# A change to a kernel

A Trainium2 kernel in raw Bass. Each change is traced through the code before it is run; then its result is given, and at the end why.

## The inputs

From the reference program:

~~~python
D_MODEL = 1024
BATCH = 1
SEQ = 1024
DEPTH = 2
DEC_BATCH = 8
DEC_SEQ = 1
PAST_LEN = 8192
PAGE_SIZE = 128
N_EVEN = (DEPTH + 1) // 2
N_ODD = DEPTH // 2
HG_H = 4
HG_DK = 128
HG_DV = D_MODEL // 2 // HG_H
NSA_H = 8
NSA_DH = D_MODEL // 2 // NSA_H
NSA_KV = 2
NSA_R = NSA_H // NSA_KV
NSA_BLK = 64
NSA_TOPK = 16
NSA_WINDOW = 512
NSA_CMP_HID = NSA_DH
NSA_QB = 128
NSA_Q = NSA_H * NSA_DH
GLA_H = 4
GLA_DK = D_MODEL // 2 // GLA_H
GLA_DV = D_MODEL // GLA_H
GLA_RANK = 16
GLA_TAU = 16.0
CHUNK = 32
D_FF = ((-(-8 * D_MODEL // 3) + 255) // 256) * 256
EPS = 1e-6
NEG = -1e30
TINY = 1e-30
HG_W = 2 * HG_H * HG_DK + 2 * HG_H * HG_DV
NSA_W = NSA_Q + 6 * NSA_KV * NSA_DH + 3 * NSA_H
EVEN_W = HG_W + NSA_W
EVEN_OUT = HG_H * HG_DV + NSA_H * NSA_DH
ODD_W = 2 * GLA_H * GLA_DK + 2 * GLA_H * GLA_DV + GLA_RANK
ODD_OUT = GLA_H * GLA_DV
kernel_name = 'hybrid_hgrn2_nsa_gla_decoder_step'
~~~

The reference program's inputs, by name, type and shape:

~~~text
x_prompt: float32 [1, 1024, 1024]
x_sample: float32 [8, 1, 1024]
cache_nsa_kv: float32 [1, 640, 128, 4, 2, 64]
cache_win_kv: float32 [1, 8, 512, 2, 2, 64]
state_hgrn: float32 [1, 8, 4, 128, 128]
state_gla: float32 [1, 8, 4, 128, 256]
page_table: int32 [8, 64]
w_in_even: float32 [1, 1024, 3352]
hg_lb_logits: float32 [2, 512]
hg_norm: float32 [1, 128]
nsa_cmp_pos: float32 [1, 2, 64, 64]
nsa_cmp_w1: float32 [1, 2, 4096, 64]
nsa_cmp_w2: float32 [1, 2, 64, 64]
w_out_even: float32 [1, 1024, 1024]
w_in_odd: float32 [1, 1024, 3088]
gla_wa2: float32 [1, 16, 512]
gla_ba: float32 [1, 512]
gla_norm: float32 [1, 256]
w_out_odd: float32 [1, 1024, 1024]
norm_mix: float32 [2, 1024]
norm_ffn: float32 [2, 1024]
norm_final: float32 [1024]
ffn_w13: float32 [2, 1024, 5632]
ffn_w2: float32 [2, 2816, 1024]
~~~

## The kernel

This version passes the check below. Parts that the changes do not touch are left out, as marked.

~~~python
from contextlib import ExitStack, contextmanager
import numpy as np
import concourse.bass as bass
from concourse import mybir
F32 = mybir.dt.float32
I32 = mybir.dt.int32
ALU = mybir.AluOpType
ACT = mybir.ActivationFunctionType
AX_X = mybir.AxisListType.X
ds = bass.ds
P = 128
DM = 1024
KT = DM // P
SEQ = 1024
NB = 8
# ... lines 16 to 18 left out
QT = SEQ // P
# ... lines 20 to 34 left out
HEADS = 4
# ... lines 36 to 40 left out
class Tally:
    def __init__(self, sem):
        self.sem, self.n, self.reg, self.start, self.per = sem, 0, None, 0, 0
# ... lines 44 to 53 left out
    def chain(self, eng, ins):
        self.up(ins)
# ... lines 56 to 61 stand in the diff
    def sem(name):
# ... lines 63 to 69 stand in the diff
    n = int(np.prod(shape))
# ... lines 71 to 75 left out
def alloc(nc, ctx, m):
    def sb(name, shape, dt=F32):
        return ctx.enter_context(nc.sbuf_tensor(name, shape, dt))
# ... lines 79 to 85 left out
    m.LB = sb("LB", [P, 2, HEADS])
# ... lines 87 to 90 left out
    m.PS = ctx.enter_context(nc.psum_tensor("PS", [P, 8, 512], F32))
# ... lines 92 to 94 left out
    m.w_in = [ctx.enter_context(nc.semaphore(f"w_in{i}")) for i in range(2)]
    m.acc_ready = [ctx.enter_context(nc.semaphore(f"acc_ready{i}")) for i in range(3)]
    m.acc_free = [ctx.enter_context(nc.semaphore(f"acc_free{i}")) for i in range(3)]
    m.pool = Tally(ctx.enter_context(nc.semaphore("pool_step")))
    m.act = Tally(ctx.enter_context(nc.semaphore("act_step")))
    m.dve = Tally(ctx.enter_context(nc.semaphore("dve_step")))
    m.t = 2
def load_tile(sp, m, off, src, kt, i=0, per=0):
    t = m.t + off
    sp.wait_ge(m.acc_ready[2], i * per + t - 1)
    sp.dma_start(m.WR[:, t % 2, 0:kt * P], src).then_inc(m.w_in[t % 2], 16)
# ... lines 106 to 119 left out
def setup(nc, m, d):
    with nc.semaphore("x_in") as x_in, nc.Block() as block:
# ... lines 122 to 165 left out
    with (nc.semaphore("sq_ready") as sq_ready, nc.semaphore("sq_added") as sq_added,
          nc.semaphore("ss_ready") as ss_ready, nc.semaphore("std_ready") as std_ready, nc.Block() as block):
# ... lines 168 to 289 left out
def lower_bounds(nc, m, d):
# ... lines 291 to 293 left out
    with nc.semaphore("logits_in") as logits_in, nc.semaphore("exp_ready") as exp_ready, nc.Block() as block:
# ... lines 295 to 307 left out
        after = t.n - 4
# ... lines 309 to 331 left out
def linear_attention(nc, m, d, gla):
    V = GV if gla else P
    VT = V // P
# ... lines 335 to 337 left out
    states_in, states_out, state_p = (d["gla_in"], d["gla_s"], d["gla_p"]) if gla else (d["hg_in"], d["hg_s"], d["hg_p"])
# ... lines 339 to 344 left out
    qT, kT, fT = take(TOK), take(TOK), None if gla else take(TOK)
    vT, gT = take(VT, TOK), take(VT, TOK)
# ... lines 347 to 356 left out
    GN = take(VT)
# ... lines 358 to 361 left out
    NBG = 1024 // V
    NG = NB // NBG
    S0 = X0[:, 0:1024].rearrange("p (b v) -> p b v", b=NBG)
    WA = X0[0:RANK + 1, 1024:1024 + HEADS * P]
# ... lines 366 to 371 left out
    CF = m.cum[:].rearrange("p a b -> p (a b)")
# ... lines 373 to 379 stand in the diff
        fs_ready = sem("fs_ready")
        wah_ready = sem("wah_ready")
        z_ready = sem("z_ready")
        ls_step = sem("ls_step")
        ln_step = sem("ln_step")
        nat_ready = sem("nat_ready")
        nat_read = sem("nat_read")
        smp_turned = sem("smp_turned")
        smp_step = sem("smp_step")
        sums_ready = sem("sums_ready")
        ex_ready = sem("ex_ready")
        qs_ready = sem("qs_ready")
        ks_ready = sem("ks_ready")
        a_ready = sem("a_ready")
        am_ready = sem("am_ready")
        as_ready = sem("as_ready")
        kt_ready = sem("kt_ready")
        kn_ready = sem("kn_ready")
        u_ready = sem("u_ready")
        s_ready = sem("s_ready")
        o_ready = sem("o_ready")
        o_read = sem("o_read")
        st_in = sem("st_in")
        st_out = sem("st_out")
        outer_ready = sem("outer_ready")
        st_ready = sem("st_ready")
        st_used = sem("st_used")
        sq_ready = sem("sq_ready")
        on_step = sem("on_step")
# ... lines 409 to 415 stand in the diff
                sp.dma_start(WA, d["wa2"]).then_inc(small_in, 16)
            sp.dma_start(GN, d["gla_gain"] if gla else d["hg_gain"]).then_inc(small_in, 16)
# ... lines 418 to 434 stand in the diff
        @block.tensor
        def _(pe):
            def turn(out, in_):
# ... lines 438 to 485 stand in the diff
                for c in range(QT):
                    if c + 1 < QT:
# ... lines 488 to 523 stand in the diff
                        else:
                            mm = turn(m.PS[:, 6 + n % 2, 0:P], ON[:, QT, v * P:(v + 1) * P])
                        mm.then_inc(turn_ready, 1)
        @block.scalar
        def _(act):
            def evac(off, dst, func, scale=1.0):
                for c, cols in CHUNKS:
# ... lines 531 to 578 stand in the diff
                    if c + 1 < QT:
# ... lines 580 to 605 stand in the diff
            def bc(x, *shape):
# ... lines 607 to 644 stand in the diff
                queries(0)
# ... lines 646 to 679 stand in the diff
                                                 in0=m.PS[:, 6 + n % 2:7 + n % 2, 0:t1 - t0], scalar=GN[:, v:v + 1],
                                                 in1=gT[:, v:v + 1, t0:t1], op0=ALU.mult, op1=ALU.mult)\
                           .then_inc(turn_read, 1)
    m.t += HEADS * NTL
# ... lines 684 to 717 left out
def prepare_attention(nc, m, d):
    NT = m.NT
    with (nc.semaphore("w_cmp_in") as w_cmp_in, nc.semaphore("z_ready") as z_ready,
          nc.semaphore("h_sum") as h_sum, nc.semaphore("h_ready") as h_ready,
          nc.semaphore("c_sum") as c_sum, nc.semaphore("c_read") as c_read,
          nc.semaphore("rows_out") as rows_out, nc.semaphore("v_turned") as v_turned, nc.semaphore("g_turned") as g_turned, nc.Block() as block):
# ... lines 724 to 774 left out
        def _(pe):
# ... lines 776 to 789 left out
            pe.wait_ge(h_ready, 2)
# ... lines 791 to 797 left out
            mm.then_inc(c_sum, 1)
# ... lines 799 to 801 left out
            mm.then_inc(c_sum, 1)
        @block.scalar
        def _(act):
            for kv in range(2):
                act.wait_ge(h_sum, kv + 1)
                act.activation(m.HC[:, kv], m.PS[0:DH, kv, 0:G * PBLK], ACT.Silu).then_inc(h_ready, 1)
# ... lines 808 to 811 left out
def attention(nc, m, d):
    assert PBLK <= TOPK
    NT, SS, PT, VN = m.NT, m.SS, m.PT, m.VN
    STEPS = [(g, kind, i) for g in range(G) for kind in range(2) for i in range(QT)]
    NS = len(STEPS)
    first_key = [0 if kind == 0 else max(0, i - WIN // P) for g, kind, i in STEPS]
    ntile = [i + 1 - f for (g, kind, i), f in zip(STEPS, first_key)]
    ngroup = [-(-n // 4) for n in ntile]
    before = np.cumsum([0] + ngroup).tolist()
    NGR = before[-1]
# ... lines 822 to 828 stand in the diff
        cp_step = sem("cp_step")
        cexp_ready = sem("cexp_ready")
        cpt_ready = sem("cpt_ready")
        cpt_read = sem("cpt_read")
        co_ready = sem("co_ready")
        co_read = sem("co_read")
        qk_ready = sem("qk_ready")
        s_ready = sem("s_ready")
        p_ready = sem("p_ready")
        pt_ready = sem("pt_ready")
        pt_read = sem("pt_read")
        pv_ready = sem("pv_ready")
        gr_ready = sem("gr_ready")
        coef_ready = sem("coef_ready")
        o_added = sem("o_added")
# ... lines 844 to 850 stand in the diff
                def scores(s):
# ... lines 852 to 890 stand in the diff
                        mm = pe.transpose(m.PS[0:DH, 4 + b, i % 4 * P:(i % 4 + 1) * P],
# ... lines 892 to 902 stand in the diff
                    turn_probs(s)
# ... lines 904 to 910 stand in the diff
                    mm.then_inc(ot_ready, 1)
        @block.scalar
# ... lines 913 to 931 stand in the diff
                for s in range(NS):
                    if s + 1 < NS:
# ... lines 934 to 947 stand in the diff
        def _(dve):
# ... lines 949 to 954 left out
            def cbc(x):
# ... lines 956 to 963 stand in the diff
                    bias = m.AS[:, g, SEQ - n:SEQ] if kind == 0 else m.AW[:, g, WIN + P - n:WIN + P]
                    dve.tensor_tensor_reduce(SS[:, s % 2, 0:n], sbank(s)[:, 0:n], bias, -1.0, 3e38, ALU.add, ALU.min,
# ... lines 966 to 1006 stand in the diff
                       .then_inc(co_read, 1)
# ... lines 1008 to 1024 stand in the diff
                score(0)
                score_waits(1)
                dve.tensor_copy(m.GR2, m.GR[:, :, 1:3]).then_inc(gr_ready, 1)
                score(1)
                for s in range(NS):
                    g, kind, i = STEPS[s]
# ... lines 1031 to 1038 stand in the diff
                        add(s - 1)
                add(NS - 1)
# ... lines 1041 to 1043 left out
def sample_memory(m):
# ... lines 1045 to 1095 left out
    m.OT = carve(W, 4356, (ROWS,), 0, DH)
# ... lines 1097 to 1103 stand in the diff
        gx_ready = sem("gx_ready")
# ... lines 1105 to 1107 left out
        pt_ready = sem("pt_ready")
        block = ctx.enter_context(nc.Block())
# ... lines 1110 to 1162 left out
        def _(dve):
# ... lines 1164 to 1207 left out
                                           v_new, ALU.mult))
# ... lines 1209 to 1215 stand in the diff
        h_sum = sem("h_sum")
# ... lines 1217 to 1241 stand in the diff
                                   start=(j == 0), stop=(j == 31))
# ... lines 1243 to 1257 stand in the diff
                        mm = pe.matmul(m.PS[u * DH:(u + 1) * DH, 5, g * DH:(g + 1) * DH], m.HS[:, u, 1, g],
                                       m.W2C[:, 1], start=True, stop=True)
# ... lines 1260 to 1281 stand in the diff
                                    m.PS[u * DH:(u + 1) * DH, 5, 0:P].rearrange("p (a b) -> p a b", b=DH))\
                       .then_inc(c_read, 1)
# ... lines 1284 to 1290 stand in the diff
        imp_sum, imp_ready = sem("imp_sum"), sem("imp_ready")
# ... lines 1292 to 1299 left out
        pt_ready, pt_read = sem("pt_ready"), sem("pt_read")
        pg_ready = sem("pg_ready")
        o_ready, ot_ready, place_ready = sem("o_ready"), sem("ot_ready"), sem("place_ready")
        block = ctx.enter_context(nc.Block())
# ... lines 1304 to 1316 left out
        def _(pe):
# ... lines 1318 to 1320 left out
            mm.then_inc(cs_ready, 1)
# ... lines 1322 to 1467 left out
        linear_attention(nc, m, d, gla=False)
# ... lines 1469 to 1473 left out
        linear_attention(nc, m, d, gla=True)
# ... lines 1475 to 1587 left out
~~~

## The check

Each version is built for the chip and then run in the instruction-level simulator with its race detector on. The run must end, and the outputs must be finite and agree with the reference within bounds. A version can fail by a data race, a semaphore race, a deadlock, NaN or inf, wrong values, a read of memory that it has not written, or a refusal by the build. The simulator fills memory that was never written with NaN and refuses most reads of bytes that still belong to an earlier tile. The race detector takes semaphore waits and drains, with what follows from them, as order. Queue order serves between TensorE's matmuls and transposes, except in the row-tile case below; on another engine it does not order a compute instruction's write after an earlier compute instruction's read, whatever the distance. It also counts as data races, when nothing orders them, two engines on one PSUM bank and 32-partition quadrant, reads included; two matmuls from different row tiles of one tiling mode into one bank and quadrant; and two Pool instructions in which different Q7 cores both read or both write the same 16 partitions, the cores being counted from each operand's start partition. A wait on an engine's compute instruction covers its earlier compute instructions. Most reads of SBUF or PSUM bytes last written under another tensor's name are refused, padding included.

## Change 1, to the kernel above

~~~diff
--- before.py
+++ after.py
@@ -56,6 +56,14 @@
         eng.wait_ge(self.sem, self.now())
 class Memory:
     pass
+ONE = 1
+@contextmanager
+def started(nc, sems):
+    for sem in sems:
+        nc.gpsimd.sem_inc(sem, ONE)
+    nc.all_engine_barrier()
+    with nc.Block() as block:
+        yield block
 @contextmanager
 def phase(nc, label):
     sems = []
@@ -63,7 +71,7 @@
         sems.append(nc.alloc_semaphore(f"{label}_{name}"))
         return sems[-1]
     with ExitStack() as ctx:
-        yield ctx, sem
+        yield ctx, sem, sems
     nc.clear_and_free_semaphores(sems)
     nc.all_engine_barrier()
 def carve(t, off, shape, p0=0, p1=P):
@@ -373,7 +381,7 @@
     b_x, b_y = m.PS[:, 3:6].rearrange("p a b -> p (a b)"), m.PS[:, 6:8].rearrange("p a b -> p (a b)")
     NLN = 0 if gla else 2
     NNAT = NLN + 2 * VT
-    with phase(nc, "gla" if gla else "hgrn") as (ctx, sem):
+    with phase(nc, "gla" if gla else "hgrn") as (ctx, sem, sems):
         small_in = sem("small_in")
         kf_ready = sem("kf_ready")
         lf_ready = sem("lf_ready")
@@ -409,7 +417,7 @@
         turn_ready = sem("turn_ready")
         turn_read = sem("turn_read")
         pst_out = sem("pst_out")
-        block = ctx.enter_context(nc.Block())
+        block = ctx.enter_context(started(nc, sems))
         @block.sync
         def _(sp):
             if gla:
@@ -418,17 +426,17 @@
             with sp.Fori(0, HEADS) as h:
                 for u in range(NTL):
                     load_tile(sp, m, u, w[ds(h * NTL + (woff + u), 1)], KT, h, NTL)
-            sp.wait_ge(st_out, HEADS * NG * 16)
-            sp.wait_ge(pst_out, HEADS * 16)
+            sp.wait_ge(st_out, HEADS * NG * 16 + ONE)
+            sp.wait_ge(pst_out, HEADS * 16 + ONE)
         @block.gpsimd
         def _(pool):
             with pool.Fori(0, HEADS) as h:
                 for c in range(QT):
-                    pool.wait_ge(ex_ready, h * QT + c + 1)
+                    pool.wait_ge(ex_ready, h * QT + c + 1 + ONE)
                     evac_wait(pool, m, 1, h, NTL)
                     if not gla:
-                        pool.wait_ge(kf_ready, h * 2 + 2)
-                    pool.wait_ge(u_ready, h * QT + max(c - 1, 0))
+                        pool.wait_ge(kf_ready, h * 2 + 2 + ONE)
+                    pool.wait_ge(u_ready, h * QT + max(c - 1, 0) + ONE)
                     pool.tensor_tensor(KS[:, c % 2], EX[:, 1:LEVELS + 2],
                                        kT[:, c * P:(c + 1) * P].unsqueeze(1).to_broadcast([P, LEVELS + 1, P]),
                                        ALU.mult).then_inc(ks_ready, 1)
@@ -438,48 +446,48 @@
                 n = in_.shape[0]
                 return pe.transpose(out, in_, m.ident[0:n, 0:n])
             with pe.Fori(0, HEADS) as h:
-                pe.wait_ge(o_read, h * (QT + 1))
-                pe.wait_ge(s_ready, h * (QT + 1))
+                pe.wait_ge(o_read, h * (QT + 1) + ONE)
+                pe.wait_ge(s_ready, h * (QT + 1) + ONE)
                 for u in range(NTL):
                     mm_tile(pe, m, u, KT, m.XN, h, NTL)
-                pe.wait_ge(turn_read, h * 3 * VT)
+                pe.wait_ge(turn_read, h * 3 * VT + ONE)
                 if gla:
-                    pe.wait_ge(wah_ready, h + 1)
+                    pe.wait_ge(wah_ready, h + 1 + ONE)
                     for c in range(QT):
                         pe.matmul(b_x[:, c * P:(c + 1) * P], A1[:, c * P:(c + 1) * P], WAH, start=True, stop=True)
                     pe.matmul(b_x[:, SEQ:TOK], WAH, A1[:, SEQ:TOK], start=True, stop=True).then_inc(z_ready, 1)
                 else:
-                    pe.wait_ge(lf_ready, h + 1)
+                    pe.wait_ge(lf_ready, h + 1 + ONE)
                 for n in range(NNAT):
                     src = fT if n < NLN else vT[:, (n - NLN) // 2]
                     if n == NLN:
                         evac_wait(pe, m, 1 + VT, h, NTL)
                     if n >= 2:
-                        pe.wait_ge(nat_read, h * NNAT + n - 1)
+                        pe.wait_ge(nat_read, h * NNAT + n - 1 + ONE)
                     for c in range(4):
                         j = n % 2 * 4 + c
                         mm = turn(m.PS[:, 6 + n % 2, c * P:(c + 1) * P], src[:, j * P:(j + 1) * P])
                     mm.then_inc(nat_ready, 1)
                 evac_wait(pe, m, NTL - 1, h, NTL)
                 if not gla:
-                    pe.wait_ge(kf_ready, h * 2 + 2)
+                    pe.wait_ge(kf_ready, h * 2 + 2 + ONE)
                 turn(m.PS[0:NB, 0, 0:P], kT[:, SEQ:TOK])
                 for v in range(VT):
                     mm = turn(m.PS[0:NB, 0, (1 + v) * P:(2 + v) * P], vT[:, v, SEQ:TOK])
                 mm.then_inc(smp_turned, 1)
-                pe.wait_ge(nat_read, (h + 1) * NNAT)
+                pe.wait_ge(nat_read, (h + 1) * NNAT + ONE)
                 if gla:
-                    pe.wait_ge(ln_step, h * 4 + 4)
-                pe.wait_ge(smp_step, h * 4 + 2)
+                    pe.wait_ge(ln_step, h * 4 + 4 + ONE)
+                pe.wait_ge(smp_step, h * 4 + 2 + ONE)
                 def sums(c):
-                    pe.wait_ge(ex_ready, h * QT + c)
+                    pe.wait_ge(ex_ready, h * QT + c + ONE)
                     for a, b in ((0, 512), (512, 1024), (1024, 1152)):
                         mm = pe.matmul(b_x[:, a:b], LN[:, c], CF[:, a:b], start=True, stop=True)
                     mm.then_inc(sums_ready, 1)
                 def outputs(c):
-                    pe.wait_ge(as_ready, h * QT + c + 1)
-                    pe.wait_ge(s_ready, h * (QT + 1) + c + 1)
-                    pe.wait_ge(o_read, h * (QT + 1) + c)
+                    pe.wait_ge(as_ready, h * QT + c + 1 + ONE)
+                    pe.wait_ge(s_ready, h * (QT + 1) + c + 1 + ONE)
+                    pe.wait_ge(o_read, h * (QT + 1) + c + ONE)
                     pe.matmul(m.PS[:, 1, 0:V], QS[:, c % 2, 0], S[:, c % 2], start=True, stop=False)
                     pe.matmul(m.PS[:, 1, 0:V], AS[:, c % 2], VN[:, c], start=False, stop=True).then_inc(o_ready, 1)
                 sums(0)
@@ -488,36 +496,36 @@
                         sums(c + 1)
                     if c >= 1:
                         outputs(c - 1)
-                    pe.wait_ge(qs_ready, (h * QT + c + 1) * 2)
-                    pe.wait_ge(ks_ready, h * QT + c + 1)
-                    pe.wait_ge(am_ready, h * QT + c)
+                    pe.wait_ge(qs_ready, (h * QT + c + 1) * 2 + ONE)
+                    pe.wait_ge(ks_ready, h * QT + c + 1 + ONE)
+                    pe.wait_ge(am_ready, h * QT + c + ONE)
                     for lv in range(LEVELS):
                         pe.matmul(b_y[:, lv * P:(lv + 1) * P], KS[:, c % 2, lv], QS[:, c % 2, 1 + lv],
                                   start=True, stop=True)
                     pe.matmul(b_y[:, LEVELS * P:], kT[:, c * P:(c + 1) * P], qT[:, c * P:(c + 1) * P],
                               start=True, stop=True).then_inc(a_ready, 1)
                     turn(m.PS[:, 0, 0:P], KS[:, c % 2, LEVELS]).then_inc(kt_ready, 1)
-                    pe.wait_ge(kn_ready, h * QT + c + 1)
-                    pe.wait_ge(s_ready, h * (QT + 1) + c + 1)
+                    pe.wait_ge(kn_ready, h * QT + c + 1 + ONE)
+                    pe.wait_ge(s_ready, h * (QT + 1) + c + 1 + ONE)
                     pe.matmul(m.PS[:, 2, 0:V], KN[:, c % 2], VN[:, c], start=True, stop=True).then_inc(u_ready, 1)
                 outputs(QT - 1)
-                pe.wait_ge(smp_step, h * 4 + 4)
+                pe.wait_ge(smp_step, h * 4 + 4 + ONE)
                 for g in range(NG):
-                    pe.wait_ge(st_ready, h * NB + g * NBG)
+                    pe.wait_ge(st_ready, h * NB + g * NBG + ONE)
                     for b in range(NBG):
                         mm = pe.matmul(b_x[:, b * V:(b + 1) * V], KM[:, g * NBG + b], VS, start=True, stop=True)
                     mm.then_inc(outer_ready, 1)
-                    pe.wait_ge(st_ready, h * NB + (g + 1) * NBG)
+                    pe.wait_ge(st_ready, h * NB + (g + 1) * NBG + ONE)
                     for b in range(NBG):
                         n = g * NBG + b
                         mm = pe.matmul(m.PS[0:NB, 5, 0:V], QM[:, n], S0[:, b], start=(n == 0), stop=(n == NB - 1))
                     mm.then_inc(st_used, 1)
-                pe.wait_ge(on_step, h * 2 + 2)
+                pe.wait_ge(on_step, h * 2 + 2 + ONE)
                 for v in range(VT):
                     for b in range(3):
                         n = v * 3 + b
                         if n >= 2:
-                            pe.wait_ge(turn_read, h * 3 * VT + n - 1)
+                            pe.wait_ge(turn_read, h * 3 * VT + n - 1 + ONE)
                         if b < 2:
                             for c in range(4):
                                 mm = turn(m.PS[:, 6 + n % 2, c * P:(c + 1) * P], ON[:, b * 4 + c, v * P:(v + 1) * P])
@@ -531,48 +539,48 @@
                     acc_wait(act, m, off, c, h, NTL)
                     act.activation(dst[:, cols], m.PS[:, c, 0:CH], func, scale=scale).then_inc(m.acc_free[c], 1)
             if gla:
-                act.wait_ge(small_in, 32)
+                act.wait_ge(small_in, 32 + ONE)
             with act.Fori(0, HEADS) as h:
-                act.wait_ge(st_out, h * (NG * 16))
-                act.wait_ge(st_used, h * NG)
+                act.wait_ge(st_out, h * (NG * 16) + ONE)
+                act.wait_ge(st_used, h * NG + ONE)
                 act.dma_start(S0, states_in[ds(h, 1), 0]).then_inc(st_in, 16)
                 if gla:
-                    act.wait_ge(z_ready, h)
+                    act.wait_ge(z_ready, h + ONE)
                     act.activation(WAH, WA[:, ds(h * P, P)], ACT.Copy).then_inc(wah_ready, 1)
-                act.wait_ge(smp_step, h * 4)
+                act.wait_ge(smp_step, h * 4 + ONE)
                 evac(0, qT, ACT.Copy if gla else ACT.Silu, P ** -0.5 if gla else 1.0)
                 evac(1, kT if gla else fT, ACT.Copy if gla else ACT.Sigmoid)
                 for v in range(VT):
                     evac(2 + v, vT[:, v], ACT.Copy)
-                act.wait_ge(turn_read, h * 3 * VT)
+                act.wait_ge(turn_read, h * 3 * VT + ONE)
                 for v in range(VT):
                     evac(2 + VT + v, gT[:, v], ACT.Silu if gla else ACT.Sigmoid)
                 if gla:
-                    act.wait_ge(z_ready, h + 1)
+                    act.wait_ge(z_ready, h + 1 + ONE)
                     act.activation(XF[:, 0:TOK], b_x[:, 0:TOK], ACT.Abs).then_inc(ls_step, 1)
-                    act.wait_ge(ls_step, h * 3 + 1)
+                    act.wait_ge(ls_step, h * 3 + 1 + ONE)
                     act.activation(XF[:, 0:TOK], XF[:, 0:TOK], ACT.Exp, scale=-1.0).then_inc(ls_step, 1)
-                    act.wait_ge(ls_step, h * 3 + 2)
+                    act.wait_ge(ls_step, h * 3 + 2 + ONE)
                     act.activation(XF[:, 0:TOK], XF[:, 0:TOK], ACT.Ln, bias=1.0).then_inc(ls_step, 1)
-                    act.wait_ge(ln_step, h * 4 + 4)
+                    act.wait_ge(ln_step, h * 4 + 4 + ONE)
                     act.activation(FS, FS, ACT.Exp).then_inc(fs_ready, 1)
                 else:
-                    act.wait_ge(kf_ready, h * 2 + 2)
+                    act.wait_ge(kf_ready, h * 2 + 2 + ONE)
                     act.activation(FS, fT[:, SEQ:TOK], ACT.Copy).then_inc(fs_ready, 1)
                     act.activation(fT[:, 0:SEQ], fT[:, 0:SEQ], ACT.Ln).then_inc(lf_ready, 1)
                 for n in range(NNAT):
-                    act.wait_ge(nat_ready, h * NNAT + n + 1)
+                    act.wait_ge(nat_ready, h * NNAT + n + 1 + ONE)
                     b, v = n % 2, (n - NLN) // 2
                     dst = LN[:, b * 4:(b + 1) * 4] if n < NLN else VN[:, b * 4:(b + 1) * 4, v * P:(v + 1) * P]
                     act.activation(dst, m.PS[:, 6 + b, :].rearrange("p (a b) -> p a b", a=4), ACT.Copy)\
                        .then_inc(nat_read, 1)
                 def expo(c):
-                    act.wait_ge(sums_ready, h * QT + c + 1)
-                    act.wait_ge(qs_ready, (h * QT + c) * 2)
-                    act.wait_ge(ks_ready, h * QT + c)
+                    act.wait_ge(sums_ready, h * QT + c + 1 + ONE)
+                    act.wait_ge(qs_ready, (h * QT + c) * 2 + ONE)
+                    act.wait_ge(ks_ready, h * QT + c + ONE)
                     act.activation(XF, b_x[:, 0:(LEVELS + 2) * P], ACT.Exp).then_inc(ex_ready, 1)
                 def out(c):
-                    act.wait_ge(o_ready, h * QT + c + 1)
+                    act.wait_ge(o_ready, h * QT + c + 1 + ONE)
                     act.activation(ON[:, c], m.PS[:, 1, 0:V], ACT.Copy).then_inc(o_read, 1)
                 expo(0)
                 for c in range(QT):
@@ -580,26 +588,26 @@
                         expo(c + 1)
                     if c >= 1:
                         out(c - 1)
-                    act.wait_ge(kt_ready, h * QT + c + 1)
+                    act.wait_ge(kt_ready, h * QT + c + 1 + ONE)
                     act.activation(KN[:, c % 2], m.PS[:, 0, 0:P], ACT.Copy).then_inc(kn_ready, 1)
                 out(QT - 1)
-                act.wait_ge(s_ready, (h + 1) * (QT + 1))
+                act.wait_ge(s_ready, (h + 1) * (QT + 1) + ONE)
                 act.dma_start(state_p[ds(h, 1)], S[:, 0]).then_inc(pst_out, 16)
                 for g in range(NG):
-                    act.wait_ge(st_ready, h * NB + (g + 1) * NBG)
+                    act.wait_ge(st_ready, h * NB + (g + 1) * NBG + ONE)
                     act.dma_start(states_out[ds(h, 1), g], S0).then_inc(st_out, 16)
                     if g + 1 < NG:
-                        act.wait_ge(st_out, h * (NG * 16) + (g + 1) * 16)
-                        act.wait_ge(st_used, h * NG + g + 1)
+                        act.wait_ge(st_out, h * (NG * 16) + (g + 1) * 16 + ONE)
+                        act.wait_ge(st_used, h * NG + g + 1 + ONE)
                         act.dma_start(S0, states_in[ds(h, 1), g + 1]).then_inc(st_in, 16)
-                act.wait_ge(st_used, (h + 1) * NG)
+                act.wait_ge(st_used, (h + 1) * NG + ONE)
                 act.activation(ON[0:NB, QT], m.PS[0:NB, 5, 0:V], ACT.Copy).then_inc(o_read, 1)
-                act.wait_ge(o_read, (h + 1) * (QT + 1))
+                act.wait_ge(o_read, (h + 1) * (QT + 1) + ONE)
                 for c in range(QT + 1):
                     n = P if c < QT else NB
                     act.activation(AM[0:n, 0:VT].rearrange("p a b -> p (a b)"), ON[0:n, c], ACT.Square,
                                    accum_out=SSQ[0:n, c:c + 1]).then_inc(sq_ready, 1)
-                    act.wait_ge(sq_ready, h * (QT + 2) + c + 1)
+                    act.wait_ge(sq_ready, h * (QT + 2) + c + 1 + ONE)
                 act.activation(SSQ, SSQ, ACT.Sqrt, bias=EPS, scale=1.0 / V).then_inc(sq_ready, 1)
         @block.vector
         def _(dve):
@@ -607,38 +615,38 @@
                 return x.to_broadcast([x.shape[0], *shape])
             m.dve.up(dve.memset(SSQ, 1.0))
             m.dve.chain(dve, dve.memset(ON[:, QT], 0.0))
-            dve.wait_ge(small_in, 32 if gla else 16)
+            dve.wait_ge(small_in, 32 if gla else 16 + ONE)
             with dve.Fori(0, HEADS) as h:
                 if gla:
-                    dve.wait_ge(ls_step, h * 3 + 3)
+                    dve.wait_ge(ls_step, h * 3 + 3 + ONE)
                     LF = LN.rearrange("p a b -> p (a b)")
                     dve.scalar_tensor_tensor(out=LF, in0=b_x[:, 0:SEQ], scalar=0.0, in1=XF[:, 0:SEQ],
                                              op0=ALU.min, op1=ALU.subtract).then_inc(ln_step, 1)
                     dve.scalar_tensor_tensor(out=FS, in0=b_x[:, SEQ:TOK], scalar=0.0, in1=XF[:, SEQ:TOK],
                                              op0=ALU.min, op1=ALU.subtract).then_inc(ln_step, 1)
-                    dve.wait_ge(ln_step, h * 4 + 2)
+                    dve.wait_ge(ln_step, h * 4 + 2 + ONE)
                     dve.tensor_scalar(LF, LF, 1.0 / TAU, None, ALU.mult).then_inc(ln_step, 1)
                     dve.tensor_scalar(FS, FS, 1.0 / TAU, None, ALU.mult).then_inc(ln_step, 1)
                 else:
                     evac_wait(dve, m, 1, h, NTL)
                     dve.tensor_scalar(fT, fT, m.LB[:, 1, ds(h, 1)], m.LB[:, 0, ds(h, 1)], ALU.mult, ALU.add)\
                        .then_inc(kf_ready, 1)
-                    dve.wait_ge(kf_ready, h * 2 + 1)
+                    dve.wait_ge(kf_ready, h * 2 + 1 + ONE)
                     dve.tensor_scalar(kT, fT, -1.0, 1.0, ALU.mult, ALU.add).then_inc(kf_ready, 1)
-                dve.wait_ge(smp_turned, h + 1)
+                dve.wait_ge(smp_turned, h + 1 + ONE)
                 dve.tensor_copy(KS8, m.PS[0:NB, 0, 0:P]).then_inc(smp_step, 1)
                 dve.tensor_copy(VS, m.PS[0:NB, 0, P:P + V]).then_inc(smp_step, 1)
-                dve.wait_ge(smp_step, h * 4 + 2)
+                dve.wait_ge(smp_step, h * 4 + 2 + ONE)
                 dve.tensor_tensor(KM, bc(KS8.unsqueeze(1), NB, P),
                                   bc(m.ident[0:NB, 0:NB].unsqueeze(2), NB, P), ALU.mult).then_inc(smp_step, 1)
                 dve.tensor_tensor(QM, bc(qT[:, SEQ:TOK].unsqueeze(1), NB, NB), m.eye8[:], ALU.mult).then_inc(smp_step, 1)
-                dve.wait_ge(pst_out, h * 16)
+                dve.wait_ge(pst_out, h * 16 + ONE)
                 dve.memset(S[:, 0], 0.0).then_inc(s_ready, 1)
                 def queries(c):
-                    dve.wait_ge(ex_ready, h * QT + c + 1)
+                    dve.wait_ge(ex_ready, h * QT + c + 1 + ONE)
                     dve.tensor_copy(DEC[:, c:c + 1], EX[:, 0, P - 1:P]).then_inc(qs_ready, 1)
                     if c >= 2:
-                        dve.wait_ge(o_ready, h * QT + c - 1)
+                        dve.wait_ge(o_ready, h * QT + c - 1 + ONE)
                     dve.tensor_tensor(QS[:, c % 2], EX[:, 0:LEVELS + 1],
                                       bc(qT[:, c * P:(c + 1) * P].unsqueeze(1), LEVELS + 1, P),
                                       ALU.mult).then_inc(qs_ready, 1)
@@ -646,34 +654,34 @@
                 for c in range(QT):
                     if c + 1 < QT:
                         queries(c + 1)
-                    dve.wait_ge(a_ready, h * QT + c + 1)
+                    dve.wait_ge(a_ready, h * QT + c + 1 + ONE)
                     dve.tensor_tensor(AM, b_y.rearrange("p (a b) -> p a b", b=P), m.lmask[:], ALU.mult)\
                        .then_inc(am_ready, 1)
-                    dve.wait_ge(am_ready, h * QT + c + 1)
+                    dve.wait_ge(am_ready, h * QT + c + 1 + ONE)
                     dve.tensor_reduce(AS[:, c % 2], AM.rearrange("p l t -> p t l"), AX_X, ALU.add)\
                        .then_inc(as_ready, 1)
-                    dve.wait_ge(u_ready, h * QT + c + 1)
-                    dve.wait_ge(s_ready, h * (QT + 1) + c + 1)
+                    dve.wait_ge(u_ready, h * QT + c + 1 + ONE)
+                    dve.wait_ge(s_ready, h * (QT + 1) + c + 1 + ONE)
                     if c >= 1:
-                        dve.wait_ge(o_ready, h * QT + c)
+                        dve.wait_ge(o_ready, h * QT + c + ONE)
                     dve.scalar_tensor_tensor(out=S[:, (c + 1) % 2], in0=S[:, c % 2], scalar=DEC[:, c:c + 1],
                                              in1=m.PS[:, 2, 0:V], op0=ALU.mult, op1=ALU.add).then_inc(s_ready, 1)
-                dve.wait_ge(fs_ready, h + 1)
+                dve.wait_ge(fs_ready, h + 1 + ONE)
                 for g in range(NG):
-                    dve.wait_ge(st_in, (h * NG + g + 1) * 16)
-                    dve.wait_ge(outer_ready, h * NG + g + 1)
+                    dve.wait_ge(st_in, (h * NG + g + 1) * 16 + ONE)
+                    dve.wait_ge(outer_ready, h * NG + g + 1 + ONE)
                     for b in range(NBG):
                         n = g * NBG + b
                         dve.scalar_tensor_tensor(out=S0[:, b], in0=S0[:, b], scalar=FS[:, n:n + 1],
                                                  in1=b_x[:, b * V:(b + 1) * V], op0=ALU.mult, op1=ALU.add)\
                            .then_inc(st_ready, 1)
-                dve.wait_ge(sq_ready, (h + 1) * (QT + 2))
+                dve.wait_ge(sq_ready, (h + 1) * (QT + 2) + ONE)
                 dve.reciprocal(SSQ, SSQ).then_inc(on_step, 1)
-                dve.wait_ge(on_step, h * 2 + 1)
+                dve.wait_ge(on_step, h * 2 + 1 + ONE)
                 dve.tensor_tensor(ON, ON, bc(SSQ.unsqueeze(2), QT + 1, V), ALU.mult).then_inc(on_step, 1)
                 for v in range(VT):
                     for b in range(3):
-                        dve.wait_ge(turn_ready, (h * VT + v) * 3 + b + 1)
+                        dve.wait_ge(turn_ready, (h * VT + v) * 3 + b + 1 + ONE)
                         t0, t1 = (b * 512, b * 512 + 512) if b < 2 else (SEQ, TOK)
                         n = v * 3 + b
                         dve.scalar_tensor_tensor(out=m.O[:, ds(h * VT + v, 1), t0:t1],
@@ -822,7 +830,7 @@
     assert NGR % 2 == 0
     def sbank(s):
         return m.PS[:, s % 2 * 2:s % 2 * 2 + 2].rearrange("p a b -> p (a b)")
-    with phase(nc, "attention") as (ctx, sem):
+    with phase(nc, "attention") as (ctx, sem, sems):
         q_ready = sem("q_ready")
         bias_ready = sem("bias_ready")
         cs_ready = sem("cs_ready")
@@ -844,7 +852,7 @@
         ot_ready = sem("ot_ready")
         ot_read = sem("ot_read")
         zeroed = m.dve.n + 2
-        block = ctx.enter_context(nc.Block())
+        block = ctx.enter_context(started(nc, sems))
         @block.tensor
         def _(pe):
             with pe.Fori(0, R) as r:
@@ -852,39 +860,39 @@
                     g, kind, i = STEPS[s]
                     k0, k1 = first_key[s] * P, (i + 1) * P
                     if s < 2:
-                        pe.wait_ge(ot_read, r * 2)
-                    pe.wait_ge(s_ready, r * NS + max(s - 1, 0))
+                        pe.wait_ge(ot_read, r * 2 + ONE)
+                    pe.wait_ge(s_ready, r * NS + max(s - 1, 0) + ONE)
                     for a in range(k0, k1, 512):
                         b = min(a + 512, k1)
                         mm = pe.matmul(sbank(s)[:, a - k0:b - k0], m.QP[:, g, i * P:(i + 1) * P],
                                        NT[:, TKS if kind == 0 else TKW, a:b], start=True, stop=True)
                     mm.then_inc(qk_ready, 1)
                 def turn_probs(s):
-                    pe.wait_ge(p_ready, r * NS + s + 1)
+                    pe.wait_ge(p_ready, r * NS + s + 1 + ONE)
                     for b in range(ngroup[s]):
                         n = before[s] + b
-                        pe.wait_ge(pt_read, r * NGR + max(n - 1, 0))
+                        pe.wait_ge(pt_read, r * NGR + max(n - 1, 0) + ONE)
                         for j in range(b * 4, min(b * 4 + 4, ntile[s])):
                             mm = pe.transpose(m.PS[:, 4 + n % 2, (j % 4) * P:(j % 4 + 1) * P],
                                               SS[:, s % 2, j * P:(j + 1) * P], m.ident[:])
                         mm.then_inc(pt_ready, 1)
                 def values(s):
                     g, kind, i = STEPS[s]
-                    pe.wait_ge(pt_read, r * NGR + before[s] + ngroup[s])
-                    pe.wait_ge(o_added, r * NS + max(s - 1, 0))
+                    pe.wait_ge(pt_read, r * NGR + before[s] + ngroup[s] + ONE)
+                    pe.wait_ge(o_added, r * NS + max(s - 1, 0) + ONE)
                     for j in range(ntile[s]):
                         mm = pe.matmul(m.PS[:, 6 + s % 2, 0:P], PT[:, s % 2, j], VN[:, kind, first_key[s] + j],
                                        start=(j == 0), stop=(j == ntile[s] - 1))
                     mm.then_inc(pv_ready, 1)
-                pe.wait_ge(q_ready, (r + 1) * 2)
-                pe.wait_ge(o_added, r * NS)
+                pe.wait_ge(q_ready, (r + 1) * 2 + ONE)
+                pe.wait_ge(o_added, r * NS + ONE)
                 for i in range(QT):
                     for g in range(G):
                         c0 = (i * G + g) * PBLK
                         mm = pe.matmul(m.PS[:, 7, c0:c0 + PBLK], m.QP[:, g, i * P:(i + 1) * P], m.KCT,
                                        start=True, stop=True)
                 mm.then_inc(cs_ready, 1)
-                pe.wait_ge(cp_step, (r + 1) * 9)
+                pe.wait_ge(cp_step, (r + 1) * 9 + ONE)
                 scores(0)
                 for b in range(2):
                     for i in range(b * 4, b * 4 + 4):
@@ -892,11 +900,11 @@
                                           m.PC[:, i].rearrange("p a b -> p (a b)"), m.ident[:])
                     mm.then_inc(cpt_ready, 1)
                 for b in range(2):
-                    pe.wait_ge(cpt_read, r * 2 + b + 1)
+                    pe.wait_ge(cpt_read, r * 2 + b + 1 + ONE)
                     for i in range(b * 4, b * 4 + 4):
                         mm = pe.matmul(m.PS[:, 6 + b, i % 4 * P:(i % 4 + 1) * P], m.PCT[:, i], m.VCB, start=True, stop=True)
                     mm.then_inc(co_ready, 1)
-                pe.wait_ge(co_read, r * 2 + 2)
+                pe.wait_ge(co_read, r * 2 + 2 + ONE)
                 for s in range(NS):
                     if s + 1 < NS:
                         scores(s + 1)
@@ -904,7 +912,7 @@
                     if s >= 1:
                         values(s - 1)
                 values(NS - 1)
-                pe.wait_ge(o_added, (r + 1) * NS)
+                pe.wait_ge(o_added, (r + 1) * NS + ONE)
                 for b in range(2):
                     for i in range(b * 4, b * 4 + 4):
                         mm = pe.transpose(m.PS[:, b, i % 4 * P:(i % 4 + 1) * P], m.OH[:, i], m.ident[:])
@@ -913,19 +921,19 @@
         def _(act):
             with act.Fori(0, R) as r:
                 act.wait_ge(m.dve.sem, zeroed)
-                act.wait_ge(qk_ready, r * NS)
+                act.wait_ge(qk_ready, r * NS + ONE)
                 for g in range(G):
                     half = slice(g * DH, (g + 1) * DH)
                     act.activation(m.QP[half, g:g + 1], NT[half, ds(r, 1), 0:SEQ], ACT.Copy).then_inc(q_ready, 1)
-                act.wait_ge(cp_step, r * 9 + 3)
+                act.wait_ge(cp_step, r * 9 + 3 + ONE)
                 act.activation(m.SC, m.SC, ACT.Exp).then_inc(cexp_ready, 1)
                 for b in range(2):
-                    act.wait_ge(cpt_ready, r * 2 + b + 1)
+                    act.wait_ge(cpt_ready, r * 2 + b + 1 + ONE)
                     act.activation(m.PCT[:, b * 4:b * 4 + 4], m.PS[0:DH, 4 + b, :].rearrange("p (a b) -> p a b", b=P),
                                    ACT.Copy).then_inc(cpt_read, 1)
                 def expo(s):
                     n = ntile[s] * P
-                    act.wait_ge(s_ready, r * NS + s + 1)
+                    act.wait_ge(s_ready, r * NS + s + 1 + ONE)
                     act.activation(SS[:, s % 2, 0:n], SS[:, s % 2, 0:n], ACT.Exp, bias=m.MX[:, s:s + 1], scale=-1.0,
                                    accum_out=m.SM[:, s:s + 1]).then_inc(p_ready, 1)
                 expo(0)
@@ -934,14 +942,14 @@
                         expo(s + 1)
                     for b in range(ngroup[s]):
                         n = before[s] + b
-                        act.wait_ge(pt_ready, r * NGR + n + 1)
-                        act.wait_ge(pv_ready, r * NS + max(s - 1, 0))
+                        act.wait_ge(pt_ready, r * NGR + n + 1 + ONE)
+                        act.wait_ge(pv_ready, r * NS + max(s - 1, 0) + ONE)
                         j0, j1 = b * 4, min(b * 4 + 4, ntile[s])
                         act.activation(PT[:, s % 2, j0:j1],
                                        m.PS[:, 4 + n % 2, 0:(j1 - j0) * P].rearrange("p (a b) -> p a b", b=P),
                                        ACT.Copy).then_inc(pt_read, 1)
                 for b in range(2):
-                    act.wait_ge(ot_ready, r * 2 + b + 1)
+                    act.wait_ge(ot_ready, r * 2 + b + 1 + ONE)
                     act.activation(m.O[:, ds(r + HEADS, 1), b * 512:b * 512 + 512], m.PS[:, b:b + 1, :], ACT.Copy)\
                        .then_inc(ot_read, 1)
         @block.vector
@@ -956,8 +964,8 @@
                 return x.unsqueeze(2).to_broadcast([P, QT, G, PBLK])
             with dve.Fori(0, R) as r:
                 def score_waits(s):
-                    dve.wait_ge(qk_ready, r * NS + s + 1)
-                    dve.wait_ge(pt_ready, r * NGR + (before[s - 1] if s else 0))
+                    dve.wait_ge(qk_ready, r * NS + s + 1 + ONE)
+                    dve.wait_ge(pt_ready, r * NGR + (before[s - 1] if s else 0) + ONE)
                 def score(s):
                     g, kind, i = STEPS[s]
                     n = ntile[s] * P
@@ -966,41 +974,41 @@
                                              m.MX[:, s:s + 1]).then_inc(s_ready, 1)
                 for g in range(G):
                     slope = m.NSL[:, ds(r, 1), g:g + 1].rearrange("p a b -> p (a b)")
-                    dve.wait_ge(s_ready, r * NS)
+                    dve.wait_ge(s_ready, r * NS + ONE)
                     dve.scalar_tensor_tensor(out=m.AS[:, g], in0=m.DIST, scalar=slope, in1=m.CAUSAL,
                                              op0=ALU.mult, op1=ALU.add).then_inc(bias_ready, 1)
                     dve.scalar_tensor_tensor(out=m.AW[:, g], in0=m.DIST[:, SEQ - WIN - P:SEQ], scalar=slope,
                                              in1=m.WINDOW, op0=ALU.mult, op1=ALU.add).then_inc(bias_ready, 1)
-                    dve.wait_ge(cpt_ready, r * 2)
+                    dve.wait_ge(cpt_ready, r * 2 + ONE)
                     dve.scalar_tensor_tensor(out=m.SC[:, :, g], in0=m.CDIST, scalar=slope, in1=m.CNEG,
                                              op0=ALU.mult, op1=ALU.add).then_inc(bias_ready, 1)
-                dve.wait_ge(coef_ready, r * NS * 2)
+                dve.wait_ge(coef_ready, r * NS * 2 + ONE)
                 dve.tensor_copy(m.GR, m.GN.rearrange("p a b r g -> p (a b) r g")[:, :, ds(r, 1), :]
                                 .rearrange("p a r g -> p a (r g)").rearrange("p (a b) g -> p a b g", b=3))\
                    .then_inc(bias_ready, 1)
-                dve.wait_ge(bias_ready, (r + 1) * 7)
-                dve.wait_ge(cs_ready, r + 1)
+                dve.wait_ge(bias_ready, (r + 1) * 7 + ONE)
+                dve.wait_ge(cs_ready, r + 1 + ONE)
                 dve.tensor_tensor(m.SC, m.SC, m.PS[:, 7, 0:256].rearrange("p (a b c) -> p a b c", a=QT, b=G), ALU.add)\
                    .then_inc(cp_step, 1)
-                dve.wait_ge(cp_step, r * 9 + 1)
+                dve.wait_ge(cp_step, r * 9 + 1 + ONE)
                 dve.tensor_reduce(m.MC, m.SC, AX_X, ALU.max).then_inc(cp_step, 1)
-                dve.wait_ge(cp_step, r * 9 + 2)
+                dve.wait_ge(cp_step, r * 9 + 2 + ONE)
                 dve.tensor_tensor(m.SC, m.SC, pbc(m.MC), ALU.subtract).then_inc(cp_step, 1)
-                dve.wait_ge(cexp_ready, r + 1)
+                dve.wait_ge(cexp_ready, r + 1 + ONE)
                 dve.tensor_tensor(m.SC, m.SC, cbc(m.CVALID), ALU.mult).then_inc(cp_step, 1)
-                dve.wait_ge(cp_step, r * 9 + 4)
+                dve.wait_ge(cp_step, r * 9 + 4 + ONE)
                 dve.tensor_reduce(m.RC, m.SC, AX_X, ALU.add).then_inc(cp_step, 1)
-                dve.wait_ge(cp_step, r * 9 + 5)
+                dve.wait_ge(cp_step, r * 9 + 5 + ONE)
                 dve.tensor_scalar(m.RC, m.RC, TINY, None, ALU.max).then_inc(cp_step, 1)
-                dve.wait_ge(cp_step, r * 9 + 6)
+                dve.wait_ge(cp_step, r * 9 + 6 + ONE)
                 dve.reciprocal(m.RC, m.RC).then_inc(cp_step, 1)
-                dve.wait_ge(cp_step, r * 9 + 7)
+                dve.wait_ge(cp_step, r * 9 + 7 + ONE)
                 dve.tensor_tensor(m.RC, m.RC, m.GR[:, :, 0], ALU.mult).then_inc(cp_step, 1)
-                dve.wait_ge(cp_step, r * 9 + 8)
+                dve.wait_ge(cp_step, r * 9 + 8 + ONE)
                 dve.tensor_tensor(m.PC[:, :, :, 0:PBLK], m.SC, pbc(m.RC), ALU.mult).then_inc(cp_step, 1)
                 for b in range(2):
-                    dve.wait_ge(co_ready, r * 2 + b + 1)
-                    dve.wait_ge(ot_ready, r * 2)
+                    dve.wait_ge(co_ready, r * 2 + b + 1 + ONE)
+                    dve.wait_ge(ot_ready, r * 2 + ONE)
                     if b == 1:
                         score_waits(0)
                     dve.tensor_copy(m.OH[:, b * 4:b * 4 + 4], m.PS[:, 6 + b, :].rearrange("p (a b) -> p a b", b=P))\
@@ -1008,17 +1016,17 @@
                 def add(s):
                     g, kind, i = STEPS[s]
                     part = m.OH[:, i, g * DH:(g + 1) * DH]
-                    dve.wait_ge(coef_ready, (r * NS + s + 1) * 2)
-                    dve.wait_ge(pv_ready, r * NS + s + 1)
+                    dve.wait_ge(coef_ready, (r * NS + s + 1) * 2 + ONE)
+                    dve.wait_ge(pv_ready, r * NS + s + 1 + ONE)
                     if kind == 0:
-                        dve.wait_ge(co_read, r * 2 + 2)
+                        dve.wait_ge(co_read, r * 2 + 2 + ONE)
                     else:
-                        dve.wait_ge(o_added, r * NS + s - QT + 1)
+                        dve.wait_ge(o_added, r * NS + s - QT + 1 + ONE)
                     dve.scalar_tensor_tensor(out=part, in0=m.PS[:, 6 + s % 2, g * DH:(g + 1) * DH],
                                              scalar=m.SM[:, s:s + 1], in1=part, op0=ALU.mult, op1=ALU.add)\
                        .then_inc(o_added, 1)
                 def invert(s):
-                    dve.wait_ge(p_ready, r * NS + s + 1)
+                    dve.wait_ge(p_ready, r * NS + s + 1 + ONE)
                     if s + 2 < NS:
                         score_waits(s + 2)
                     dve.reciprocal(m.SM[:, s:s + 1], m.SM[:, s:s + 1]).then_inc(coef_ready, 1)
@@ -1031,8 +1039,8 @@
                     invert(s)
                     if s + 2 < NS:
                         score(s + 2)
-                    dve.wait_ge(gr_ready, r + 1)
-                    dve.wait_ge(coef_ready, (r * NS + s) * 2 + 1)
+                    dve.wait_ge(gr_ready, r + 1 + ONE)
+                    dve.wait_ge(coef_ready, (r * NS + s) * 2 + 1 + ONE)
                     dve.tensor_tensor(m.SM[:, s:s + 1], m.SM[:, s:s + 1], m.GR2[:, i, kind, g:g + 1], ALU.mult)\
                        .then_inc(coef_ready, 1)
                     if s >= 1:
@@ -1097,7 +1105,7 @@
     m.TV = carve(W, 4420, (ROWS,), 0, DH)
 def sample_window(nc, m, d):
     C = m.CT
-    with phase(nc, "window") as (ctx, sem):
+    with phase(nc, "window") as (ctx, sem, sems):
         table_in, win_in = sem("table_in"), sem("win_in")
         sn_ready = sem("sn_ready")
         pe_step, act_step = sem("pe_step"), sem("act_w")
@@ -1209,7 +1217,7 @@
             t.chain(dve, dve.tensor_tensor(m.OWT, m.OWT, m.PS[0:DH, 5, 0:ROWS], ALU.add))
 def sample_compress(nc, m, d):
     HALF = NPG // 2
-    with phase(nc, "compress") as (ctx, sem):
+    with phase(nc, "compress") as (ctx, sem, sems):
         tab_in, w_in = sem("tab_in"), sem("w_cmp_in")
         page_in = [sem(f"page_in{u}") for u in range(2)]
         bias_sum, bias_ready = sem("bias_sum"), sem("bias_ready")
@@ -1217,25 +1225,25 @@
         h_ready = sem("h_ready")
         c_sum = sem("c_sum")
         c_read = sem("c_read")
-        block = ctx.enter_context(nc.Block())
+        block = ctx.enter_context(started(nc, sems))
         @block.sync
         def _(sp):
             sp.dma_start(m.PTAB, d["pages"]).then_inc(tab_in, 16)
             sp.dma_start(m.W1C, d["w1_c"]).then_inc(w_in, 16)
             sp.dma_start(m.PEJ, d["pe_c"]).then_inc(w_in, 16)
             sp.dma_start(m.W2C, d["w2_hd"]).then_inc(w_in, 16)
-            sp.wait_ge(tab_in, 16)
+            sp.wait_ge(tab_in, 16 + ONE)
             with sp.Fori(0, NB) as b:
                 for u in range(2):
                     with sp.Fori(0, HALF) as n:
                         page = sp.value_load(m.PTAB[0:1, ds(b * NPG + (n + u * HALF), 1)], min_val=0,
                                              max_val=d["cmp"].shape[0] - 1)
-                        sp.wait_ge(h_sum, b * 2 + max(u - 1, 0))
+                        sp.wait_ge(h_sum, b * 2 + max(u - 1, 0) + ONE)
                         sp.dma_start(m.PB[:, u, ds(n, 1)].rearrange("p n a b c -> p n (a b c)"), d["cmp"][ds(page, 1)]
                                      .rearrange("n p c -> p n c")).then_inc(page_in[u], 16)
         @block.tensor
         def _(pe):
-            pe.wait_ge(w_in, 48)
+            pe.wait_ge(w_in, 48 + ONE)
             for kv in range(2):
                 for j in range(32):
                     mm = pe.matmul(m.PS[0:DH, 7, kv:kv + 1], m.W1C[:, kv, j], m.PEJ[:, kv, j:j + 1],
@@ -1243,15 +1251,15 @@
             mm.then_inc(bias_sum, 1)
             with pe.Fori(0, NB) as b:
                 for u in range(2):
-                    pe.wait_ge(page_in[u], b * (HALF * 16) + HALF * 16)
-                    pe.wait_ge(h_ready, b * 4 + max(u - 1, 0) * 2)
+                    pe.wait_ge(page_in[u], b * (HALF * 16) + HALF * 16 + ONE)
+                    pe.wait_ge(h_ready, b * 4 + max(u - 1, 0) * 2 + ONE)
                     for kv in range(2):
                         for j in range(32):
                             mm = pe.matmul(m.PS[0:DH, u * 2 + kv, 0:P].rearrange("p (a b) -> p a b", b=4),
                                            m.W1C[:, kv, j], m.PB[:, u, :, kv, j], start=(j == 0), stop=(j == 31))
                     mm.then_inc(h_sum, 1)
-                    pe.wait_ge(h_ready, b * 4 + u * 2 + 2)
-                    pe.wait_ge(c_read, b * 4 + u * 2)
+                    pe.wait_ge(h_ready, b * 4 + u * 2 + 2 + ONE)
+                    pe.wait_ge(c_read, b * 4 + u * 2 + ONE)
                     pe.matmul(m.PS[:, 4, 0:P], m.W2C.rearrange("p a b -> p (a b)"), m.HS[:, u, 0].rearrange("p a b -> p (a b)"),
                               start=True, stop=True)
                     for g in range(G):
@@ -1260,22 +1268,22 @@
                     mm.then_inc(c_sum, 1)
         @block.scalar
         def _(act):
-            act.wait_ge(bias_ready, 1)
+            act.wait_ge(bias_ready, 1 + ONE)
             with act.Fori(0, NB) as b:
                 for u in range(2):
-                    act.wait_ge(h_sum, b * 2 + u + 1)
-                    act.wait_ge(c_sum, b * 2 + max(u - 1, 0))
+                    act.wait_ge(h_sum, b * 2 + u + 1 + ONE)
+                    act.wait_ge(c_sum, b * 2 + max(u - 1, 0) + ONE)
                     for kv in range(2):
                         act.activation(m.HS[:, u, kv].rearrange("p g (n h) -> p n g h", h=2),
                                        m.PS[0:DH, u * 2 + kv, 0:P].rearrange("p (n g h) -> p n g h", g=G, h=2),
                                        ACT.Silu, bias=m.BIA[:, kv:kv + 1]).then_inc(h_ready, 1)
         @block.vector
         def _(dve):
-            dve.wait_ge(bias_sum, 1)
+            dve.wait_ge(bias_sum, 1 + ONE)
             dve.tensor_copy(m.BIA, m.PS[0:DH, 7, 0:2]).then_inc(bias_ready, 1)
             with dve.Fori(0, NB) as b:
                 for u in range(2):
-                    dve.wait_ge(c_sum, b * 2 + u + 1)
+                    dve.wait_ge(c_sum, b * 2 + u + 1 + ONE)
                     dve.tensor_copy(m.KCS[:, ds(b * G, G), u * BLK:(u + 1) * BLK],
                                     m.PS[0:DH, 4, 0:P].rearrange("p (a b) -> p a b", b=BLK)).then_inc(c_read, 1)
                     dve.tensor_copy(m.VCS[u * DH:(u + 1) * DH, ds(b * G, G)],
@@ -1284,7 +1292,7 @@
 def sample_select(nc, m, d):
     C = m.CT
     NK = TOPK * BLK
-    with phase(nc, "select") as (ctx, sem):
+    with phase(nc, "select") as (ctx, sem, sems):
         ptj_in = sem("ptj_in")
         cs_ready, cs_neg, ce_ready = sem("cs_ready"), sem("cs_neg"), sem("ce_ready")
         pc_ready = sem("pc_ready")
~~~

### Trace

1. Hunks in order.
- Helpers: `ONE = 1` and `started(nc, sems)` appear. The latter issues `nc.gpsimd.sem_inc(sem, ONE)` per semaphore, then `nc.all_engine_barrier()`, then opens a Block. `phase` now yields `ctx, sem, sems`.
- `linear_attention`: unpacks three values, enters `started(nc, sems)`, and adds `+ ONE` to waits on sync, Pool, PE, ACT and DVE.
- `attention`: same.
- `sample_window`: unpacking only.
- `sample_compress`: unpacking, `started`, and shifted waits.
- `sample_select`: unpacking only.
No buffer, bank, shape or address index changes.

2. Are all of a phase's semaphores in `sems` when `started` runs? `sem(name)` appends to the same list. In linear attention the last one is `pst_out = sem("pst_out")`, directly before the block. In attention it is `ot_read`, then `zeroed`, then the block. In compress it is `c_read`, then the block. Each list is complete at the call, so each phase semaphore begins its block at 1.

3. Does the preset happen before every other increment and wait? Pool issues the increments, and `nc.all_engine_barrier()` follows on all engines before any block body. Body increments from ACT, DVE, PE and DMAs come after the barrier. The increments are sequencer instructions on the queue that then joins the barrier, and they touch no memory data. The previous phase's clear is followed by its own `nc.all_engine_barrier()`, so clear, preset and first use form a chain. At exit, ExitStack closes the Block before `nc.clear_and_free_semaphores(sems)`, as before.

4. Is any phase left half converted? Window and select keep the printed `block = ctx.enter_context(nc.Block())`, get no preset, and have no `+ ONE` in their waits. Their base stays 0. Whether some hidden line also calls `phase` cannot be seen; the five printed callers all unpack three values.

5. Linear attention, first trip, h=0. PE waits `o_read >= 1` and `s_ready >= 1`: both are 1, so they pass, as 0 did before. ACT waits `st_out >= 1`, `st_used >= 1`, `smp_step >= 1`: all pass. DVE waits `pst_out >= 1` before `memset(S[:, 0])`, raising `s_ready` to 2. PE `outputs(0)` waits `s_ready >= 0+0+1+1 = 2`, exactly the memset. Pool at c=0 waits `ex_ready >= 2`, which is one `expo`, and `u_ready >= 1`.

6. Middle trip, h=1, c=3, QT=8. Pool waits `ex_ready >= 8+3+1+1 = 13`: base 1 plus 12 exponentials, the right count. `u_ready >= 8+2+1 = 11`, or 10 updates, which frees slot c%2=1 from c=1. DVE waits `o_ready >= 8+3+1 = 12`, or 11 outputs. Last trip h=3: sync waits `st_out >= 4*NG*16+1`. For gla NG=2, so 129; for hgrn NG=1, so 65. These equal 128 and 64 of DMA increments plus one.

7. A wait left short? For gla, `dve.wait_ge(small_in, 32 if gla else 16 + ONE)` parses as 32 for gla and 17 for hgrn. The gla phase loads WA and GN, 16 each, so small_in goes 1, 17, 33 when each DMA adds 16 as a unit; 32 is reached only with both. The hgrn case is exact. The Trainium skill, in its DMA page, says that the 16 is made of per-engine +1 writes, so a partial count of 32 could be reached with one share outstanding. Does that expose GN?

8. Following GN in gla. DVE reads `scalar=GN[:, v:v + 1]` only in the final evacuation. Before that, DVE in h=0 waits `ls_step >= 0+3+1 = 4`, raised by ACT's three activations. ACT issued them after `act.wait_ge(small_in, 32 + ONE)`, which is 33 and needs all 32 DMA increments. ACT's WAH copy uses WA after that same wait. So DVE's GN read is ordered through ACT even if its own wait passes one share early. As a semaphore race: with base 1 no single DMA gives 32, so no alternative whole increment meets it. The omission leaves the data covered.

9. DMA-completion semaphores starting at 1. small_in, st_in, st_out, pst_out, tab_in, w_in and page_in now carry one Pool increment before the DMA increments. The Trainium skill's DMA rules say to dedicate a semaphore, have it at 0 at first DMA use, and wait for multiples of 16. This is against that advice. Does the arithmetic break? Every changed wait is 16k+1, except the 32 above, and the DMA adds 16 to whatever is there. The DMAs still carry `then_inc(..., 16)`. Nothing printed shows an increment rule that would be violated at the instruction, nor a hang: st_in at h=0, g=0 waits 17 and receives 16 on base 1. A checker enforcing the zero start would refuse it; no printed line shows one. This stays open as a risk.

10. Attention, R=4, NS=2·2·8=32. r=0: PE waits `q_ready >= 3`, two ACT copies on base 1. `o_added >= 1` passes. `cp_step >= 10` is nine DVE steps. DVE waits `bias_ready >= 8`, seven increments: 2·(2+1)+1 = 7. ACT waits `cp_step >= 4`, three steps. Middle, s=5, r=1: PE `s_ready >= 32+4+1 = 37`, 36 scores, so bank pair s%2=1 was read at s=3. `add(5)`: `coef_ready >= (32+6)*2+1 = 77`, 76 increments, since `invert` and the multiply give two per step. The multiply's wait is `(32+5)*2+1+1 = 76`, after 75 increments. Last, r=3: `o_added >= 129`, 128 adds.

11. Does attention mix bases? `act.wait_ge(m.dve.sem, zeroed)` stays unshifted; m.dve.sem lives in `alloc`, outside `sems`, so its base is unchanged. The same holds for acc_free, acc_ready, w_in of `m` and the `evac_wait`/`load_tile` helpers. DVE's left-out lines 949-954 show no change in the diff; nothing is assumed about them.

12. Compress. sync waits `tab_in >= 17` before `value_load` of PTAB. b=0: `h_sum >= 1` passes. PE waits `w_in >= 49`, three DMAs. `page_in[u]`: HALF=32, so 512+1 at b=0 and 7·512+512+1 = 4097 at b=7, matching 8·32·16 plus one. `h_ready` at b=2, u=1: before the matmul, 8+0+1 = 9, eight activations; afterwards 8+2+2+1 = 13, twelve. `c_read` waits 8+2+1 = 11, ten copies, two per unit over five units. ACT's `bias_ready >= 2` meets DVE's single increment on base 1. DVE's `bias_sum >= 2` likewise.

13. A wait on a phase semaphore left without `+ ONE` would let a reader in early. Going through the printed bodies of the three converted phases, sync, Pool, PE, ACT and DVE, only the gla branch of step 7 lacks it. No wait exceeds the total raised, so no stall is introduced.

14. Weighing. The counts shift uniformly and the preset is fenced by a barrier. The riskiest access is the gla GN read under the 32 wait, closed by ACT's `act.wait_ge(small_in, 32 + ONE)` through DVE's `ls_step` wait. The remaining doubt is the non-zero start of DMA semaphores, which would appear as a refusal if checked. The expectation is that the version runs and agrees with the reference.

Verdict before the run: it passes the check (chance of passing: 72 in 100).

### Result

The version failed with a semaphore race.

~~~text
SemaphoreRace: DVE (I-8042) waits for semaphore $136 gla_small_in >= 32, which can be met part-way through SP (I-6979) (incremented it to 17), SP (I-6980) (incremented it to 33): on hardware the wait may pass before all of it has landed.
~~~

## Trying a fix

Step 7 named this line: `32 if gla else 16 + ONE` leaves 32 in gla, and `gla_small_in` runs 1, 17 (I-6979), 33 (I-6980). DVE I-8042 can pass with one share outstanding; step 8 wrongly excused it as covered by ACT. The repair must count both DMAs whole, at 33.

~~~diff
--- before.py
+++ after.py
@@ -616,5 +616,5 @@
             m.dve.up(dve.memset(SSQ, 1.0))
             m.dve.chain(dve, dve.memset(ON[:, QT], 0.0))
-            dve.wait_ge(small_in, 32 if gla else 16 + ONE)
+            dve.wait_ge(small_in, (32 if gla else 16) + ONE)
             with dve.Fori(0, HEADS) as h:
                 if gla:
~~~

With the brackets DVE waits for 33 in gla, which is the preset plus both full DMA increments, and still for 17 in hgrn. No partial count can meet 33, and the total raised reaches it, so no stall arises. The printed waits of the converted phases hold no second case of this precedence slip. The message itself shows DMA counts of 17 and 33 accepted on a base of 1. A fault in left-out lines remains a small risk. Chance of passing: 93 in 100.

The patched version passed the check.

The run confirms the cure: with the brackets DVE's wait counts both gla loads whole, and hgrn's wait is unchanged. Nothing of the change is given up. The run also bears out that no second fault was hidden behind this one in the simulator; the patched version was not run on a chip. No other printed wait needs mending.

## Why change 1 failed

A wait on a DMA semaphore, for loads that its engine does not already know to have landed, is sound only at a count that they reach when all of them have landed, with any further increment ordered after the wait or after those it counts. The message reports a count that breaks this, and the Trainium skill's DMA page gives the per-engine increments behind it. Before the change the base was 0, so the gla count was such a total.

On a chip the wait may pass early, but the printed reader of `GN` on DVE comes after `ls_step`, which ACT raises only after `act.wait_ge(small_in, 32 + ONE)`. So in the printed code no stale `GN` read follows; the wait by itself is unsound, the data covered by another chain. Chip behaviour was not run.

The trace in hindsight. Step 7 found the line, its parse and the partial count; step 8 then dismissed the fault: "As a semaphore race: with base 1 no single DMA gives 32, so no alternative whole increment meets it." It assumed that only whole increments count, although step 7 had cited the per-engine +1 writes. Step 8's chain protects the `GN` data, not the wait, and step 14 let it close both.

Step 9 held a non-zero start of DMA semaphores as a risk left open, and step 14 as the remaining doubt. The patched version still starts them at 1 and passes, so this check does not refuse it for these semaphores, which DMAs of SP and ACT raise. The skill page's advice of 0 at first DMA use stands for the chip, not run.

The deciding count of step 13, that only the gla branch lacks `+ ONE`, holds. Step 1's "same" for `attention` is too wide, though nothing turns on it: the diff shifts waits there on PE, ACT and DVE only.

To carry over. When a change offsets semaphore wait values, evaluate each new expression with Python's precedence for every branch, and check that each wait on a DMA semaphore, for DMAs that its engine does not already know to have landed, equals the base plus whole increments of its DMAs (16 each here), and that any increment it does not count is ordered after the wait or after those it counts. A later order that protects the data does not make such a wait sound.
